# A change to a kernel

A Trainium2 kernel in raw Bass. Each change is traced through the code before it is run; then its result is given, and at the end why.

## The inputs

From the reference program:

~~~python
D_MODEL = 1024
BATCH = 1
SEQ = 512
DEPTH = 2
DEC_BATCH = 1
DEC_SEQ = 64
PAST_LEN = 512
CHUNK = 64
Q_BLOCK = 128
N_AB_LAYERS = (DEPTH + 1) // 2
N_MLA_LAYERS = DEPTH // 2
HEAD_DIM = 64
FOX_HEADS = 8
SB_HEADS = 8
FOX_W = FOX_HEADS * HEAD_DIM
SB_W = SB_HEADS * HEAD_DIM
AB_IN = 3 * FOX_W + FOX_HEADS + 3 * SB_W
AB_MIX = FOX_W + SB_W
FORGET_BIAS_INIT = 3.0
MLA_HEADS = 16
QK_NOPE = 64
QK_ROPE = 32
V_DIM = 64
Q_LORA = 384
KV_LORA = 256
MLA_DOWN = Q_LORA + KV_LORA + QK_ROPE
ROPE_BASE = 10000.0
N_GROUPS = 4
EXPERTS_PER_GROUP = 8
TOP_K_IN_GROUP = 2
EXPERT_HIDDEN = 256
DEEPNORM_ALPHA = (2 * DEPTH) ** 0.25
DEEPNORM_BETA = (8 * DEPTH) ** -0.25
LN_EPS = 1e-5
RMS_EPS = 1e-6
NEG_INF = -1e30
kernel_name = 'hybrid_fox_stickbreak_mla_hmoe_stream_step'
~~~

The reference program's inputs, by name, type and shape:

~~~text
x_prompt: float32 [1, 512, 1024]
x_sample: float32 [1, 64, 1024]
cache_fox_k: float32 [1, 1, 512, 8, 64]
cache_fox_v: float32 [1, 1, 512, 8, 64]
cache_fox_logf: float32 [1, 1, 512, 8]
cache_sb_k: float32 [1, 1, 512, 8, 64]
cache_sb_v: float32 [1, 1, 512, 8, 64]
cache_mla_ckv: float32 [1, 1, 512, 256]
cache_mla_krope: float32 [1, 1, 512, 32]
ab_w_in: float32 [1, 1024, 3080]
ab_b_forget: float32 [1, 8]
ab_w_out: float32 [1, 1024, 1024]
mla_w_down: float32 [1, 1024, 672]
mla_g_q: float32 [1, 384]
mla_g_kv: float32 [1, 256]
mla_w_uq: float32 [1, 384, 1536]
mla_w_ukv: float32 [1, 256, 2048]
mla_w_out: float32 [1, 1024, 1024]
moe_w_group: float32 [2, 1024, 4]
moe_b_group: float32 [2, 4]
moe_w_router: float32 [2, 4, 1024, 8]
moe_b_router: float32 [2, 4, 8]
moe_w_gate: float32 [2, 4, 8, 1024, 256]
moe_w_up: float32 [2, 4, 8, 1024, 256]
moe_w_down: float32 [2, 4, 8, 256, 1024]
ln_g: float32 [2, 2, 1024]
ln_b: float32 [2, 2, 1024]
~~~

## The kernel

This version passes the check below. Parts that the changes do not touch are left out, as marked.

~~~python
from contextlib import ExitStack
import concourse.bass as bass
from concourse import mybir
F32 = mybir.dt.float32
F32R = mybir.dt.float32r
I32 = mybir.dt.int32
U32 = mybir.dt.uint32
ALU = mybir.AluOpType
ACT = mybir.ActivationFunctionType
AX_X = mybir.AxisListType.X
P = 128
BANK = 512
D = 1024
J = D // P
SEQ, NEW, PAST = 512, 64, 512
T = SEQ + NEW
NT = 5
TP = NT * P
ROWS = [P, P, P, P, NEW]
KEYS = SEQ + PAST + NEW
NEW_AT = SEQ + PAST
VB = 9
KEY_RANGE = [(0, P), (0, 2 * P), (0, 3 * P), (0, 4 * P), (SEQ, KEYS)]
HD = 64
HEADS = 8
ROPE = 32
QW = HD + ROPE
Q_LORA, KV_LORA = 384, 256
JQ, JC = Q_LORA // P, KV_LORA // P
DOWN = Q_LORA + KV_LORA + ROPE
GROUPS, PER_GROUP, NE = 4, 8, 32
EH = 256
JE = EH // P
CB = 64
RING = 4
DEEP = 6
TRIP = 2
XRING = 6
YRING = 4
FIRST = NE - TRIP
NB_MAX = NE + (2 * T) // CB
MORE = -(-T // CB) - 1
NB_TAB = -(-NB_MAX // RING) * RING + RING
ALPHA = 4.0 ** 0.25
LN_EPS, RMS_EPS = 1e-5, 1e-6
NEG = -1e30
FAR = 1e6
UNITS = 2 * NT
BLOCKS_OF = [1, 2, 3, 4, 5]
# ... lines 50 to 56 stand in the diff
        eng.wait_ge(sem, count)
    eng.sem_inc(passed, 1)
class Steps:
    def __init__(self, eng, sem, base=0, passed=None):
        self.eng, self.sem, self.base, self.n, self.passed = eng, sem, base, 0, passed
    def then(self, ins):
        self.n += 1
        ins.then_inc(self.sem, 1)
        self.eng.wait_ge(self.sem, self.base + self.n)
        if self.passed is not None:
            self.eng.sem_inc(self.passed, 1)
class Core:
    def __init__(self, nc, ctx, dram):
        self.nc, self.ctx = nc, ctx
        self.x_rows = dram["x_rows"]
        self.x_t = dram["x_t"]
        self.w_ab = dram["w_ab"]
        self.w_f = dram["w_f"]
        self.b_f = dram["b_f"]
        self.logf_past = dram["logf_past"]
        self.k_past = dram["k_past"]
        self.v_past = dram["v_past"]
        self.w_out = dram["w_out"]
        self.w_latent_d = dram["w_latent"]
        self.w_rope_d = dram["w_rope"]
        self.g_q = dram["g_q"]
        self.g_kv = dram["g_kv"]
# ... lines 84 to 107 left out
        def sb(name, shape, dt=F32):
            return ctx.enter_context(nc.sbuf_tensor(name, shape, dt))
        self.psum = ctx.enter_context(nc.psum_tensor("psum", [P, 8, BANK], F32))
        self.passed = ctx.enter_context(nc.semaphore("passed"))
# ... lines 112 to 116 left out
        self.sb = sb
# ... lines 118 to 122 left out
        self.logits = sb("logits", [P, NT, GROUPS + NE])
# ... lines 124 to 153 left out
def banks(k, first, count):
    return k.psum[:, first:first + count, :].rearrange("p b n -> p (b n)")
class Gates:
    def __init__(self, k):
# ... lines 158 to 180 left out
        self.z = banks(k, 0, 2)[0:HEADS, 0:T]
        self.trans = banks(k, 2, 1)
# ... lines 183 to 191 left out
    def store(self, sp):
# ... lines 193 to 197 left out
        sp.dma_start(k.o_logf_s.rearrange("a b t h -> (a b t) h"), self.tok[0:NEW, 4, :]).then_inc(self.out, 16)
        sp.wait_ge(self.out, 48)
    def fill(self, pool):
# ... lines 201 to 205 left out
        for n, (dst, value) in enumerate(((k.half[:], -0.5), (self.ones, 1.0), (k.cum_tok[NEW:P, 4, :], 0.0))):
# ... lines 207 to 219 left out
        step(pool.memset(k.beyond[NEW:P, 4:5], 1000.0))
# ... lines 221 to 227 left out
        step(pool.memset(k.slot_id[NEW:P, :, 4], 0.0))
# ... lines 229 to 277 left out
    def copy_turned(self, dve):
        dve.wait_ge(self.tok_t, 1)
        dve.wait_ge(self.filled, 5)
        for n, dst in enumerate((self.tok, self.k.cum_tok)):
            at = n * NT * HEADS
            self.nc.vector.tensor_copy(dst[:, 0:4, :], self.trans[:, at:at + 4 * HEADS].rearrange("p (t h) -> p t h", h=HEADS)).then_inc(self.tok_e, 1)
            self.nc.vector.tensor_copy(dst[0:NEW, 4, :], self.trans[0:NEW, at + 4 * HEADS:at + 5 * HEADS]).then_inc(self.tok_e, 1)
# ... lines 285 to 290 left out
def attend(k, mla, m, gates=None):
    nc, passed = k.nc, k.passed
    PAIRS, SB_PAIRS = 8, 4
    tag = "mla" if mla else "ab"
    with ExitStack() as c:
        sb = lambda n, s, d=F32: c.enter_context(nc.sbuf_tensor(f"{tag}_{n}", s, d))
# ... lines 297 to 300 left out
        probsT = sb("probsT", [P, 2, 2, 5, P])
# ... lines 302 to 313 left out
            room = k.xT[:, :, :].rearrange("p j n -> p (j n)")
            cumk = [[room[:, (2 * a + h) * KEYS:(2 * a + h + 1) * KEYS] for h in range(2)] for a in range(2)]
            qh = [[sb(f"q{a}{h}", [P, T]) for h in range(2)] for a in range(2)]
            kT = [sb(f"kT{a}", [P, KEYS]) for a in range(2)]
            kh = [[kT[a], kT[a]] for a in range(2)]
            vT = sb("vT", [P, T])
            k_tok = sb("k_tok", [P, NT, P])
            bias = sb("bias", [P, ROOM])
            rest = bias
            cumq = sb("cumq", [P, 2, NT])
            ones = sb("ones", [P, T])
        if mla:
            names = ("zeroed projected proj_act proj_dve scores_ready scored probs_ready probsT_ready "
                     "probsT_used o_ready o_done dve_step rot_step roped evened")
        else:
            names = ("zeroed hi0 hi1 hi2 lo0 lo1 lo2 kp_in0 kp_in1 vp_in0 vp_in1 cumk_in0 cumk_in1 cumq_ready projected proj_act proj_dve k_out v_out "
                     "scores_ready scored bias_ready bias_step probs_ready probsT_ready probsT_used o_ready o_done "
                     "dve_step act_step soft_ready masked rest_done logit_ready evened")
        s = {n: sem(n) for n in names.split()}
        s.update({f"w{n}_in": w_in for n, w_in in enumerate(m["w_in"] if mla else k.wp_in)})
        n_zeroed = 5 if mla else 8
        STEPS = 6 if mla else 5
        before_evened = 0 if mla else UNITS * SB_PAIRS
        slot = lambda u: banks(k, SCORE_BANK[u], 2 if u // 2 == NT - 1 else 1)
        def at_unit(a, u):
            h, t = u % 2, u // 2
            at = h * (EVEN + ODD) + (EVEN if t % 2 else 0)
# ... lines 341 to 347 stand in the diff
        by_half = lambda a: a.rearrange("p (b n) -> p b n", b=2)
        def of_parity(each, p, par):
            return p * (each // 2) + (each - par * (each // 2))
        def each_pair(eng, pair):
            if mla:
                with eng.Fori(0, PAIRS // 2 - 1) as i:
                    pair(2 * i, 0, "mla", True)
                    pair(2 * i + 1, 1, "mla", True)
                pair(PAIRS - 2, 0, "mla", True)
                pair(PAIRS - 1, 1, "mla", False)
                return
            with eng.Fori(0, SB_PAIRS // 2) as i:
                pair(2 * i, 0, "sb", True)
                pair(2 * i + 1, 1, "sb", True)
            for p in range(SB_PAIRS, PAIRS):
                pair(p, p % 2, "fox", p + 1 < PAIRS)
        def steps_after(after, u):
            return [name for name in after if after[name] == u]
        with nc.Block() as block:
            @block.sync
            def _(sp):
                row = lambda a, at: a[bass.ds(at, 1), :, :].rearrange("a p n -> p (a n)")
                def load_w(p, n):
                    if mla:
                        hold(sp, passed, (s["projected"], STEPS * p))
                        sp.dma_start(wq[:], row(k.w_uq, p)).then_inc(s["w0_in"], 16)
                        sp.dma_start(wkv[:], row(k.w_ukv, p)).then_inc(s["w1_in"], 16)
# ... lines 375 to 377 left out
                def load_past(p, par, fox):
# ... lines 379 to 382 left out
                    if fox:
                        fox_p = p - SB_PAIRS
                        if fox_p >= 2:
                            hold(sp, passed, (s["bias_ready"], UNITS * (fox_p - 1)))
                        for h in range(2):
                            sp.dma_start(cumk[par][h], k.cum_d[bass.ds(2 * fox_p + h, 1), :].to_broadcast([P, KEYS])).then_inc(s[f"cumk_in{par}"], 16)
                def store(p, par, kind, kv):
# ... lines 390 to 393 left out
                    full, new = (v_all[par][:, 0:4, :], v_all[par][0:NEW, 8, :]) if kv else (k_tok[:, 0:4, :], k_tok[0:NEW, 4, :])
                    out = s["v_out"] if kv else s["k_out"]
                    sp.dma_start(o_p.rearrange("(t p) c -> p t c", p=P)[:, :, bass.ds(at * P, P)], full).then_inc(out, 16)
# ... lines 397 to 419 left out
                else:
# ... lines 421 to 431 left out
                    sp.wait_ge(s["probsT_ready"], UNITS * PAIRS)
# ... lines 433 to 436 left out
            def _(pe):
# ... lines 438 to 461 left out
                def project_mla(p, par, step):
                    order = list(MLA_AFTER).index(step)
                    more = {"q": [(s["w0_in"], 16 * (p + 1))], "k": [], "q4": [(s["w1_in"], 16 * (p + 1))], "v": [],
                            "t4": [(s["roped"], p + 1)], "t": []}[step]
                    banks_free(p, order, *more)
                    group = lambda dst, pairs: [nc.tensor.matmul(dst, a, b, start=(n == 0), stop=(n == len(pairs) - 1)) for n, (a, b) in enumerate(pairs)][-1]
                    q_tile = lambda t: [(m["cqT"][:, j, t * P:t * P + ROWS[t]], wq[:, j, :]) for j in range(JQ)]
                    k_part = lambda lo, hi: [(wkv[:, j, 0:P], m["ckvT"][:, j, lo:hi]) for j in range(JC)]
                    v_block = lambda b, rows: [(m["ckvT"][:, j, b * P:b * P + rows], wkv[:, j, P:2 * P]) for j in range(JC)]
                    turn = lambda dst, h, t: nc.tensor.transpose(dst, q_tok[0:ROWS[t], t, h, :], k.ident[0:ROWS[t], 0:ROWS[t]])
                    if step == "q":
                        for t in range(4):
                            last = group(k.psum[:, 6 + t // 2, (t % 2) * 2 * QW:(t % 2 + 1) * 2 * QW], q_tile(t))
                    elif step == "q4":
                        group(proj[0:NEW, 0:2 * QW], q_tile(4))
                        last = group(proj[:, BANK:BANK + NEW], k_part(NEW_AT, KEYS))
                    elif step == "k":
                        group(proj[:, 0:BANK], k_part(0, BANK))
                        last = group(proj[:, BANK:2 * BANK], k_part(BANK, 2 * BANK))
                    elif step == "v":
                        for b in range(8):
                            last = group(proj[:, b * P:(b + 1) * P], v_block(b, P))
                    elif step == "t4":
                        group(proj[0:NEW, 0:P], v_block(8, NEW))
                        for h in range(2):
                            last = turn(proj[0:QW, BANK + h * NEW:BANK + (h + 1) * NEW], h, 4)
                    else:
                        for h in range(2):
                            for t in range(4):
# ... lines 491 to 504 stand in the diff
                    if width > BANK:
                        last = nc.tensor.matmul(slot(u)[0:rows, BANK:width], q, key[:, BANK:width], start=True, stop=True)
                    last.then_inc(s["scores_ready"], 1)
# ... lines 508 to 517 stand in the diff
                    rows = ROWS[t]
                    n = NT * p + t
                    hold(pe, passed, (s["probsT_used"], UNITS * p + 2 * t + 2), (s["o_done"], n), *([(s[f"vp_in{par}"], of_parity(16, p, par))] if t == 4 and not mla else []))
                    first_block = 0 if t < 4 else 4
                    for b in range(BLOCKS_OF[t]):
                        for h in range(2):
                            last = nc.tensor.matmul(bank_o[h * HD:(h + 1) * HD, 0:rows], v_all[par][:, first_block + b, h * HD:(h + 1) * HD],
                                                    probsT[:, t % 2, h, b, 0:rows], start=(b == 0), stop=(b == BLOCKS_OF[t] - 1))
                    last.then_inc(s["o_ready"], 1)
                def pair(p, par, kind, more):
# ... lines 528 to 543 stand in the diff
                for step in after:
                    project(0, 0, step)
                    if step == "v1":
                        gates.turn(pe)
                if not mla:
                    pe.wait_ge(gates.tok_e, 4)
                each_pair(pe, pair)
            copied = list(MLA_AFTER) if mla else ["q1", "k1", "kt", "v1", "vt"]
            after_of = MLA_AFTER if mla else AB_AFTER
            def splits(split, p, par, u):
                if mla:
                    return
                last = lambda ahead: isinstance(p, int) and p + ahead >= PAIRS
                if u == 1 and not last(1):
                    split(p + 1, 1 - par, 2)
                if u == 4 and not last(2):
                    split(p + 2, par, 0)
                if u == 8 and not last(2):
                    split(p + 2, par, 1)
            def first_copies(split, copy_out, gates_part):
                if not mla:
                    split(0, 0, 0)
                    split(0, 0, 1)
                    gates_part()
                for step in copied:
                    copy_out(0, 0, step)
                    if not mla:
                        {"q1": lambda: split(0, 0, 2), "k1": lambda: split(1, 1, 0), "v1": lambda: split(1, 1, 1)}.get(step, lambda: None)()
            @block.scalar
            def _(act):
# ... lines 574 to 577 left out
                copy = lambda dst, src, scale=1.0: nc.scalar.activation(dst, src, ACT.Copy, scale=scale)
                def copy_out(p, par, step):
# ... lines 580 to 586 left out
                    if mla:
                        last = {
                            "q": lambda: copy(q_tok[:, 0:2, :, :].rearrange("p t h c -> p (t h c)"), proj[:, 0:4 * QW]),
                            "q4": lambda: copy(q_tok[0:NEW, 4, :, :].rearrange("p h c -> p (h c)"), proj[0:NEW, 0:2 * QW]),
                            "k": lambda: copy(kh[par][0][0:HD, 0:NEW_AT], proj[0:HD, :]),
                            "v": lambda: copy(v_all[par][:, 0:4, :].rearrange("p b c -> p (b c)"), proj[:, 0:BANK]),
                            "t4": lambda: copy(v_all[par][0:NEW, 8, :], proj[0:NEW, 0:P]),
                            "t": lambda: copy(qh[par][0][:, 0:SEQ], proj[0:QW, 0:BANK]),
                        }[step]()
                    else:
                        last = {
                            "q1": lambda: copy(by_half(qh[par][0][0:HD, :]), halves[0:HD], HD ** -0.5),
                            "k1": lambda: copy(kT[par][:, 0:HT], halves[:, 0, :]),
                            "kt": lambda: copy(k_tok[:, 0:4, :].rearrange("p t c -> p (t c)"), proj[:, 0:BANK]),
                            "v1": lambda: copy(vT[:, 0:HT], halves[:, 0, :]),
                            "vt": lambda: copy(v_all[par][:, 0:4, :].rearrange("p t c -> p (t c)"), proj[:, 0:BANK]),
                        }[step]()
                    last.then_inc(s["proj_act"], 1)
                def split(p, par, n):
                    used = STEPS * (p - 1) + (2, 4)[n] if n < 2 else STEPS * p + 1
                    waits = [] if isinstance(p, int) and p == 0 and n < 2 else [(s["projected"], used)]
                    hold(act, passed, (s[f"w{n}_in"], 16 * (p + 1)), *waits)
                    split_hi(nc, w_hi[(par + n) % 2][:], wp[n][:]).then_inc(s[f"hi{n}"], 1)
                def soften(p, u):
                    _, t, rows, _, width = unit_of(u)
                    n = UNITS * p + u
                    z, r = slot(u)[0:rows, 0:width], at_unit(rest, u)[0:rows]
                    steps = Steps(act, s["act_step"], base=2 * n, passed=passed)
                    hold(act, passed, (s["scores_ready"], n + 1), room_free(s["scored"], p, u))
                    steps.then(nc.scalar.activation(r, z, ACT.Abs))
                    steps.then(nc.scalar.activation(r, r, ACT.Exp, scale=-1.0))
                    nc.scalar.activation(r, r, ACT.Ln, bias=1.0).then_inc(s["soft_ready"], 1)
                def exponent(p, u, kind):
                    _, t, rows, _, width = unit_of(u)
                    n = UNITS * p + u
                    ready = (s["logit_ready"], n + 1) if kind == "sb" else (s["scored"], n + 1)
                    hold(act, passed, ready, room_free(s["probsT_ready"], p, u))
                    if kind == "sb":
                        nc.scalar.activation(at_unit(probs, u)[0:rows], at_unit(score, u)[0:rows], ACT.Exp).then_inc(s["probs_ready"], 1)
                    else:
                        nc.scalar.activation(at_unit(probs, u)[0:rows], at_unit(score, u)[0:rows], ACT.Exp, scale=-1.0,
                                             bias=small[0:rows, u % NT, 0:1], accum_out=small[0:rows, u % NT, 1:2]).then_inc(s["probs_ready"], 1)
                def turn_out(p, u):
                    h, t, rows, _, _ = unit_of(u)
# ... lines 631 to 639 stand in the diff
                        for step in copied if more else []:
# ... lines 641 to 657 stand in the diff
                each_pair(act, pair)
            @block.vector
            def _(dve):
                v = nc.vector
                if mla:
                    v.memset(q_tok[NEW:P, 4, :, :], 0.0).then_inc(s["zeroed"], 1)
                    v.memset(small[:], 0.0).then_inc(s["zeroed"], 1)
                else:
                    for a in range(2):
                        v.memset(qh[a][0][HD:P, :], 0.0).then_inc(s["zeroed"], 1)
                        v.memset(qh[a][1][0:HD, :], 0.0).then_inc(s["zeroed"], 1)
                    v.memset(ones[:], 1.0).then_inc(s["zeroed"], 1)
                for a in range(2):
                    v.memset(v_all[a][NEW:P, 8, :], 0.0).then_inc(s["zeroed"], 1)
                v.memset(probsT[:, :, :, 4, :], 0.0).then_inc(s["zeroed"], 1)
                dve.wait_ge(s["zeroed"], n_zeroed)
                if not mla:
                    gates.split_x_lo(dve)
                def rotate(p):
                    steps = Steps(dve, s["rot_step"], base=p, passed=passed)
                    half = ROPE // 2
                    x1, x2 = q_tok[:, :, :, HD:HD + half], q_tok[:, :, :, HD + half:QW]
                    both = lambda a: a.unsqueeze(2).to_broadcast([P, NT, 2, half])
                    hold(dve, passed, (s["proj_act"], STEPS * p + 2), (s["proj_dve"], STEPS * p + 2))
                    v.tensor_tensor(rot[:, 0], x1, both(m["cos"][:]), ALU.mult)
                    v.tensor_tensor(rot[:, 1], x2, both(m["sin"][:]), ALU.mult)
# ... lines 684 to 687 left out
                def copy_out(p, par, step):
# ... lines 689 to 695 left out
                    if mla:
                        def q4():
                            v.tensor_copy(kh[par][0][0:HD, NEW_AT:KEYS], proj[0:HD, BANK:BANK + NEW])
                            return v.tensor_copy(kh[par][1][0:HD, NEW_AT:KEYS], proj[HD:P, BANK:BANK + NEW])
                        def t4():
                            v.tensor_copy(qh[par][0][:, SEQ:T], proj[0:QW, BANK:BANK + NEW])
                            return v.tensor_copy(qh[par][1][:, SEQ:T], proj[0:QW, BANK + NEW:BANK + 2 * NEW])
# ... lines 703 to 710 left out
                    else:
# ... lines 712 to 714 left out
                        last = {
                            "q1": lambda: v.tensor_scalar(by_half(qh[par][1][HD:P, :]), halves[HD:P], HD ** -0.5, None, ALU.mult),
                            "k1": k1,
                            "kt": lambda: v.tensor_copy(k_tok[0:NEW, 4, :], proj[0:NEW, BANK:BANK + P]),
                            "v1": lambda: v.tensor_copy(vT[:, HT:T], halves[:, 1, :]),
                            "vt": lambda: v.tensor_copy(v_all[par][0:NEW, 8, :], proj[0:NEW, BANK:BANK + P]),
# ... lines 721 to 727 left out
                def logits(p, u, kind):
                    _, t, rows, _, width = unit_of(u)
                    n = UNITS * p + u
                    hold(dve, passed, (s["scores_ready"], n + 1), *([(s["bias_ready"], n + 1 - UNITS * SB_PAIRS)] if kind == "fox" else []),
                         room_free(s["probs_ready"], p, u))
                    add = at_unit(bias, u)[0:rows] if kind == "fox" else m["mask"][0:rows, m["mask_width"][t] - width:m["mask_width"][t]]
                    v.tensor_tensor_reduce(out=at_unit(score, u)[0:rows], in0=slot(u)[0:rows, 0:width], in1=add,
                                           scale=-1.0 if kind == "fox" else -float(QW) ** -0.5, scalar=3e38, op0=ALU.add, op1=ALU.min,
                                           accum_out=small[0:rows, u % NT, 0:1]).then_inc(s["scored"], 1)
                def softplus(p, u):
                    _, t, rows, _, width = unit_of(u)
                    n = UNITS * p + u
                    hold(dve, passed, (s["soft_ready"], n + 1), room_free(s["probs_ready"], p, u))
                    v.scalar_tensor_tensor(at_unit(score, u)[0:rows], slot(u)[0:rows, 0:width], 0.0,
                                           at_unit(rest, u)[0:rows], ALU.max, ALU.add).then_inc(s["rest_done"], 1)
                def stick(p, u):
                    _, t, rows, _, width = unit_of(u)
                    n = UNITS * p + u
                    hold(dve, passed, (s["masked"], n + 1))
                    steps = Steps(dve, s["dve_step"], base=n, passed=passed)
                    steps.then(v.tensor_tensor_scan(at_unit(rest, u)[0:rows][:, ::-1], ones[0:rows, 0:width],
                                                    at_unit(score, u)[0:rows][:, ::-1], 0.0, ALU.mult, ALU.add))
                    v.tensor_tensor(at_unit(score, u)[0:rows], slot(u)[0:rows, 0:width], at_unit(rest, u)[0:rows],
                                    ALU.subtract).then_inc(s["scored"], 1)
                def even(p, u):
                    _, t, rows, _, _ = unit_of(u)
                    n = UNITS * p + u
                    steps = Steps(dve, s["dve_step"], base=n, passed=passed)
                    hold(dve, passed, (s["probs_ready"], n + 1))
                    steps.then(v.reciprocal(small[0:rows, u % NT, 2:3], small[0:rows, u % NT, 1:2]))
                    v.tensor_scalar(at_unit(probs, u)[0:rows], at_unit(probs, u)[0:rows], small[0:rows, u % NT, 2:3], None, ALU.mult).then_inc(s["evened"], 1)
                def finish(p, t, kind):
                    rows = ROWS[t]
                    place = {"sb": p + PAIRS - SB_PAIRS, "fox": p - SB_PAIRS, "mla": p}[kind]
                    hold(dve, passed, (s["o_ready"], NT * p + t + 1))
                    v.tensor_copy(mixT[:, bass.ds(place * TP + t * P, rows)], bank_o[:, 0:rows]).then_inc(s["o_done"], 1)
                def pair(p, par, kind, more):
                    def copies(u):
                        for step in copied if more else []:
# ... lines 767 to 773 stand in the diff
                    else:
                        if kind == "fox":
                            fox_p = p - SB_PAIRS
                            if fox_p:
                                hold(dve, passed, (s["bias_ready"], UNITS * fox_p))
# ... lines 779 to 802 stand in the diff
                each_pair(dve, pair)
            if not mla:
                @block.gpsimd
                def _(pool):
                    gates.fill(pool)
                    pool.wait_ge(s["zeroed"], n_zeroed)
                    fills = {x: pool.to_reg(x) for x in (NEG, 0.0)}
                    def decay(p, par, u):
                        h, t, rows, lo, width = unit_of(u)
                        n = UNITS * p + u
                        fox_p = p - SB_PAIRS
                        steps = Steps(pool, s["bias_step"], base=UNITS * fox_p + u, passed=passed)
                        hold(pool, passed, *([(s[f"cumk_in{par}"], of_parity(32, fox_p, par)), (s["cumq_ready"], fox_p + 1)] if u == 0 else []),
                             room_free(s["scored"], p, u))
                        steps.then(pool.tensor_scalar(at_unit(bias, u)[0:rows], cumk[par][h][0:rows, lo:lo + width], -1.0,
                                                      cumq[0:rows, h, t:t + 1], ALU.mult, ALU.add))
                        d = at_unit(bias, u)[0:rows, width - rows:width]
                        pool.affine_select(out=d, in_=d, compare_op=ALU.is_ge, fill=fills[NEG], base=0, pattern=[[-1, rows]],
                                           channel_multiplier=1).then_inc(s["bias_ready"], 1)
                    def cut(p, u, src, fill, done):
                        _, t, rows, _, width = unit_of(u)
                        hold(pool, passed, (s[src], UNITS * p + u + 1))
                        d = at_unit(score, u)[0:rows, width - rows:width]
                        pool.affine_select(out=d, in_=d, compare_op=ALU.is_gt, fill=fills[fill], base=0, pattern=[[-1, rows]],
                                           channel_multiplier=1).then_inc(s[done], 1)
                    def pair(p, par, kind, more):
                        if kind == "fox":
# ... lines 830 to 836 stand in the diff
                        for u in range(2, UNITS):
                            cut(p, u, "scored", NEG, "logit_ready")
                            if u + 1 < UNITS:
                                cut(p, u + 1, "rest_done", 0.0, "masked")
                    each_pair(pool, pair)
def load_gate_up(k, sp, layer, expert, gu_in, parts):
    row, at = k.w_gate_up[layer, bass.ds(expert, 1)].rearrange("a p n -> p (a n)"), 0
    for part in parts:
        wide = part.shape[1] * 2 * EH
        sp.dma_start(part.rearrange("p j n -> p (j n)"), row[:, at:at + wide]).then_inc(gu_in, 16)
        at += wide
def gate_up_tile(parts, j):
    for part in parts:
        if j < part.shape[1]:
            return part[:, j, :]
        j -= part.shape[1]
def load_down(k, sp, layer, expert, dn_in, dn):
    sp.dma_start(dn.rearrange("p j n -> p (j n)"), k.w_down[layer, bass.ds(expert, 1)].rearrange("a p n -> p (a n)")).then_inc(dn_in, 16)
def prefetch_w_out(k, sp, layer, halves):
    for h in halves:
        sp.dma_start(k.w_gu[h][0].rearrange("p j n -> p (j n)"), k.w_out[layer, h]).then_inc(k.w_out_in[layer][h], 16)
def prefetch_gate_up(k, sp, layer, slots):
    for n in slots:
        load_gate_up(k, sp, layer, n, k.gu_in[layer][n], k.w_gu[n])
def prefetch_down(k, sp, layer, slots):
    for n in slots:
        load_down(k, sp, layer, n, k.dn_in[layer][n], k.w_dn[n])
def mix_out(k, tag, layer):
    nc = k.nc
    with ExitStack() as c:
        sb = lambda n, s, d=F32: c.enter_context(nc.sbuf_tensor(f"{tag}_{n}", s, d))
# ... lines 868 to 879 left out
        xtr = banks(k, 2, 2)
        y = lambda t: banks(k, 4 + 2 * (t % 2), 2)
        lg = banks(k, 0, 1)
# ... lines 883 to 889 left out
        with nc.Block() as block:
            @block.sync
            def _(sp):
                if layer == 0:
                    sp.dma_start(k.x[:, 0:4, :], k.x_rows[0:SEQ, :].rearrange("(t p) d -> p t d", p=P)).then_inc(p_in, 16)
                    sp.dma_start(k.x[0:NEW, 4, :], k.x_rows[SEQ:T, :]).then_inc(p_in, 16)
# ... lines 896 to 906 left out
            def _(pe):
# ... lines 908 to 931 left out
                def logits(t):
                    pe.wait_ge(xt_act, t + 1)
                    pe.wait_ge(xt_dve, t + 1)
                    if t == 0:
                        pe.wait_ge(pad, 1)
                        pe.wait_ge(p_in, n_p)
                    else:
                        pe.wait_ge(logit_done, t)
                    for j in range(J):
                        last = nc.tensor.matmul(lg[:, 0:GROUPS + NE], k.xT[:, j, t * P:(t + 1) * P], wr[:, j, :],
                                                start=(j == 0), stop=(j == J - 1))
                    last.then_inc(logit_mm, 1)
                for t in range(NT):
# ... lines 945 to 947 left out
                    if t >= 2:
                        logits(t - 2)
                logits(NT - 2)
                turn_x(NT - 1)
                logits(NT - 1)
            @block.scalar
            def _(act):
                def copy(tr, t, done):
                    nc.scalar.activation(k.xT[:, 0:4, t * P:t * P + ROWS[t]], tr[:, 0:BANK].rearrange("p (j q) -> p j q", q=P)[:, :, 0:ROWS[t]],
                                         ACT.Copy).then_inc(done, 1)
# ... lines 958 to 967 left out
                for t in range(NT):
                    if t + 2 < NT:
                        copy_mix(t + 2)
                    if t >= 1:
                        act.wait_ge(xt_ready, t)
                        copy(xtr, t - 1, xt_act)
                act.wait_ge(xt_ready, NT)
                copy(xtr, NT - 1, xt_act)
            @block.vector
            def _(dve):
                def copy(tr, t, done):
                    nc.vector.tensor_copy(k.xT[:, 4:8, t * P:t * P + ROWS[t]],
                                          tr[:, BANK:].rearrange("p (j q) -> p j q", q=P)[:, :, 0:ROWS[t]]).then_inc(done, 1)
# ... lines 981 to 986 left out
                def copy_x(t):
                    dve.wait_ge(xt_ready, t + 1)
                    copy(xtr, t, xt_dve)
                def add_bias(t):
                    dve.wait_ge(logit_mm, t + 1)
                    nc.vector.tensor_tensor(k.logits[:, t, :], lg[:, 0:GROUPS + NE], br[:], ALU.add).then_inc(logit_done, 1)
# ... lines 993 to 1024 left out
        last = nc.vector.bn_stats(stats[0:r, t % 2, h, :], x[:, h * BANK:(h + 1) * BANK])
# ... lines 1026 to 1037 left out
def route(k, tag, layer, r):
    nc = k.nc
    NX = NB_TAB - NE
    with ExitStack() as c:
        sb = lambda n, s, d=F32: c.enter_context(nc.sbuf_tensor(f"{tag}_{n}", s, d))
# ... lines 1043 to 1059 left out
        both = sb("both", [P, NT + 1, NE])
# ... lines 1061 to 1086 left out
        cum = banks(k, 0, 1)
        tot = cum[:, NT * NE:(NT + 1) * NE]
        lps = banks(k, 2, 1)
        with nc.Block() as block:
# ... lines 1091 to 1128 left out
            def _(dve):
                v = nc.vector
                steps = Steps(dve, steps_s)
                steps.then(v.tensor_copy(glog[:, :, 0:GROUPS], k.logits[:, :, 0:GROUPS]))
# ... lines 1133 to 1143 left out
                for t in range(NT):
                    last = v.tensor_tensor(elog[:, t, :].rearrange("p (g e) -> p g e", e=PER_GROUP),
                                           k.logits[:, t, GROUPS:].rearrange("p (g e) -> p g e", e=PER_GROUP),
# ... lines 1147 to 1225 left out
def experts(k, tag, layer, r):
    nc, passed = k.nc, k.passed
    with ExitStack() as c:
        sb = lambda n, s, d=F32: c.enter_context(nc.sbuf_tensor(f"{tag}_{n}", s, d))
# ... lines 1230 to 1247 left out
        gu = lambda s: banks(k, s, 1)
        y = lambda s: banks(k, 2 + s, 1)
        xtr = lambda s: banks(k, 4 + s, 1)
        htr = lambda s: banks(k, 6 + s, 1)
# ... lines 1252 to 1272 left out
        with nc.Block() as block:
# ... lines 1274 to 1301 left out
            def _(pool):
# ... lines 1303 to 1330 left out
                for b in range(FIRST):
                    if b + XRING < FIRST:
                        gather(b + XRING)
                    elif b + XRING < FIRST + TRIP:
# ... lines 1335 to 1435 left out
def combine(k, tag, layer, r, m=None):
    nc = k.nc
    half = ROPE // 2
    with ExitStack() as c:
        sb = lambda n, s, d=F32: c.enter_context(nc.sbuf_tensor(f"{tag}_{n}", s, d))
# ... lines 1441 to 1448 left out
        if m is not None:
# ... lines 1450 to 1455 left out
            xt_ready, xt_act, p_in, past_in, z_ready, squared, mean_done, inv_done, normed, turned, turned_q, turned_k, rot_step, filled = (
                sem(n) for n in ("xt_ready xt_act p_in past_in z_ready squared mean_done inv_done normed turned turned_q turned_k "
                                 "rot_step filled").split())
            xtr = banks(k, 0, 2)
            z = lambda t: banks(k, 2 + 2 * (t % 2), 2)
            tr = banks(k, 6, 2)
        with nc.Block() as block:
            @block.sync
            def _(sp):
# ... lines 1465 to 1492 left out
                sp.dma_start(k.o_ckv_s.rearrange("a b t c -> (a b t) c"), ckv[0:NEW, 4, :]).then_inc(m["latents_out"], 16)
                sp.dma_start(k.o_kr_p.rearrange("a b (t p) c -> p (a b t) c", p=P), kr[:, 0:4, :]).then_inc(m["latents_out"], 16)
                sp.dma_start(k.o_kr_s.rearrange("a b t c -> (a b t) c"), kr[0:NEW, 4, :]).then_inc(m["latents_out"], 16)
                sp.wait_ge(past_in, 80)
            @block.vector
            def _(dve):
# ... lines 1499 to 1528 left out
                def norm(t):
# ... lines 1530 to 1546 left out
                    if t >= 2:
                        dve.wait_ge(turned, t - 1)
# ... lines 1549 to 1551 left out
                def copy_k(t):
                    rows = ROWS[t]
                    at = NEW_AT if t == 4 else t * P
                    dve.wait_ge(turned, t + 1)
# ... lines 1556 to 1607 left out
            def _(act):
# ... lines 1609 to 1638 left out
                def copy_q(t):
                    rows = ROWS[t]
                    act.wait_ge(turned, t + 1)
# ... lines 1642 to 1657 left out
            if m is not None:
                @block.tensor
                def _(pe):
# ... lines 1661 to 1679 left out
                    def turn(t):
# ... lines 1681 to 1689 left out
                        nc.tensor.transpose(tr[0:ROPE, BANK + 2 * P:BANK + 2 * P + rows], kr[0:rows, t, :], k.ident[0:rows, 0:rows]).then_inc(turned, 1)
# ... lines 1691 to 1699 left out
    sb = lambda n, s, d=F32: k.ctx.enter_context(k.nc.sbuf_tensor(f"moe{layer}_{n}", s, d))
# ... lines 1701 to 1743 left out
_OUTS = [
    ("o_y_p", (1, SEQ, D)), ("o_y_s", (1, NEW, D)),
# ... lines 1746 to 1748 left out
    ("o_fk_s", (1, 1, NEW, HEADS, HD)), ("o_fv_s", (1, 1, NEW, HEADS, HD)), ("o_logf_s", (1, 1, NEW, HEADS)),
    ("o_sk_s", (1, 1, NEW, HEADS, HD)), ("o_sv_s", (1, 1, NEW, HEADS, HD)),
    ("o_ckv_s", (1, 1, NEW, KV_LORA)), ("o_kr_s", (1, 1, NEW, ROPE)),
]
def _laid_out(np, a):
# ... lines 1754 to 1774 left out
    pos = np.concatenate([np.arange(SEQ), PAST + np.arange(NEW), np.zeros(TP - T)]).astype(np.float32)
# ... lines 1776 to 1801 left out
    rows = lambda n: dram[n].rearrange("a b t h d -> (a b t) (h d)")
# ... lines 1803 to 1807 left out
~~~

## The check

Each version is built for the chip and then run in the instruction-level simulator with its race detector on. The run must end, and the outputs must be finite and agree with the reference within bounds. A version can fail by a data race, a semaphore race, a deadlock, NaN or inf, wrong values, a read of memory that it has not written, or a refusal by the build. The simulator fills memory that was never written with NaN and refuses most reads of bytes that still belong to an earlier tile.

## Change 1, to the kernel above

~~~diff
--- before.py
+++ after.py
@@ -50,7 +50,7 @@
 WIDTH = [hi - lo for lo, hi in KEY_RANGE]
 EVEN, ODD = max(WIDTH[0::2]), max(WIDTH[1::2])
 ROOM = 2 * (EVEN + ODD)
-LEAD = 3
+SB_LEAD, LEAD = 3, 4
 SCORE_BANK = [0, 1, 2, 3, 0, 1, 2, 3, 0, 2]
 def hold(eng, passed, *counts):
     for sem, count in counts:
@@ -341,7 +341,8 @@
             return a[:, at:at + WIDTH[t]]
         def room_free(sem, p, u):
             return (sem, UNITS * p + u - 3 if u >= 4 else UNITS * p)
-        bank_t, bank_o = banks(k, 4, 1), banks(k, 5, 1)
+        bank_o = banks(k, 5, 1)
+        turned = lambda u: banks(k, 5, 1)[:, P:] if u % 2 and u != 7 else banks(k, 4, 1)
         proj = banks(k, 6, 2)
         HT = T // 2
         halves = proj.rearrange("p (b n) -> p b n", b=2)[:, :, 0:HT]
@@ -491,14 +492,15 @@
                                 last = turn(proj[0:QW, h * BANK + t * P:h * BANK + (t + 1) * P], h, t)
                     last.then_inc(s["projected"], 1)
                 project, after = (project_mla, MLA_AFTER) if mla else (project_ab, AB_AFTER)
-                def scores(p, par, u):
+                def scores(p, par, u, lead):
                     h, t, rows, lo, width = unit_of(u)
                     n = UNITS * p + u
                     if u == 0:
                         hold(pe, passed, (s["proj_act"], STEPS * (p + 1)), (s["proj_dve"], STEPS * (p + 1)),
                              *([] if mla else [(s[f"kp_in{par}"], of_parity(16, p, par))]))
-                    elif u >= LEAD:
-                        hold(pe, passed, (s["scored"], n - LEAD + (2 if u == UNITS - 1 else 1)))
+                    elif u >= lead:
+                        used = u - 3 + (u % 2) if u >= UNITS - 2 else u - 4
+                        hold(pe, passed, (s["scored"], n - u + max(used, u - lead) + 1))
                     q = qh[par][h][0:QW, t * P:t * P + rows] if mla else qh[par][h][:, t * P:t * P + rows]
                     key = kh[par][h][0:QW, lo:lo + width] if mla else kh[par][h][:, lo:lo + width]
                     last = nc.tensor.matmul(slot(u)[0:rows, 0:min(width, BANK)], q, key[:, 0:min(width, BANK)], start=True, stop=True)
@@ -508,10 +510,11 @@
                 def turn(p, u, kind):
                     _, t, rows, _, _ = unit_of(u)
                     n = UNITS * p + u
-                    hold(pe, passed, (s["probs_ready"], n + 1) if kind == "sb" else (s["evened"], n + 1 - before_evened), (s["probsT_used"], n))
+                    hold(pe, passed, (s["probs_ready"], n + 1) if kind == "sb" else (s["evened"], n + 1 - before_evened),
+                         (s["probsT_used"], n if u in (0, 7, 8) else n - 1))
                     for b in range(BLOCKS_OF[t]):
                         wide = NEW if b == 4 else P
-                        last = nc.tensor.transpose(bank_t[0:wide, b * rows:(b + 1) * rows],
+                        last = nc.tensor.transpose(turned(u)[0:wide, b * rows:(b + 1) * rows],
                                                    at_unit(probs, u)[0:rows, b * P:b * P + wide], k.ident[0:rows, 0:rows])
                     last.then_inc(s["probsT_ready"], 1)
                 def values(p, par, t):
@@ -528,16 +531,18 @@
                     def projections(u):
                         for step in steps_after(after, u) if more else []:
                             project(p + 1, 1 - par, step)
-                    for u in range(LEAD):
-                        scores(p, par, u)
+                    lead = SB_LEAD if kind == "sb" else LEAD
+                    for u in range(lead):
+                        scores(p, par, u, lead)
                     projections(-1)
                     for u in range(UNITS):
                         turn(p, u, kind)
-                        if u + LEAD < UNITS:
-                            scores(p, par, u + LEAD)
+                        if u >= 2 and u % 2 == 0:
+                            values(p, par, u // 2 - 1)
+                        if u + lead < UNITS:
+                            scores(p, par, u + lead, lead)
                         projections(u)
-                        if u % 2:
-                            values(p, par, u // 2)
+                    values(p, par, NT - 1)
                 pe.wait_ge(s["zeroed"], n_zeroed)
                 if not mla:
                     gates.products(pe)
@@ -631,9 +636,9 @@
                     n = UNITS * p + u
                     hold(act, passed, (s["probsT_ready"], n + 1), (s["o_ready"], NT * p + t - 1 if t >= 2 else NT * p))
                     full = min(BLOCKS_OF[t], 4)
-                    last = copy(probsT[:, t % 2, h, 0:full, 0:rows], bank_t[:, 0:full * rows].rearrange("p (b q) -> p b q", q=rows))
+                    last = copy(probsT[:, t % 2, h, 0:full, 0:rows], turned(u)[:, 0:full * rows].rearrange("p (b q) -> p b q", q=rows))
                     if t == 4:
-                        last = copy(probsT[0:NEW, t % 2, h, 4, 0:NEW], bank_t[0:NEW, 4 * NEW:5 * NEW])
+                        last = copy(probsT[0:NEW, t % 2, h, 4, 0:NEW], turned(u)[0:NEW, 4 * NEW:5 * NEW])
                     last.then_inc(s["probsT_used"], 1)
                 def pair(p, par, kind, more):
                     def copies(u):
@@ -641,17 +646,18 @@
                             if after_of[step] == u:
                                 copy_out(p + 1, 1 - par, step)
                     if kind == "sb":
-                        for u in range(LEAD):
+                        for u in range(SB_LEAD):
                             soften(p, u)
-                    exponent(p, 0, kind)
-                    exponent(p, 1, kind)
+                    lead = (SB_LEAD if kind == "sb" else LEAD) - 1
+                    for u in range(lead):
+                        exponent(p, u, kind)
                     copies(-1)
                     for u in range(UNITS):
                         turn_out(p, u)
-                        if kind == "sb" and u + LEAD < UNITS:
-                            soften(p, u + LEAD)
-                        if u + 2 < UNITS:
-                            exponent(p, u + 2, kind)
+                        if kind == "sb" and u + SB_LEAD < UNITS:
+                            soften(p, u + SB_LEAD)
+                        if u + lead < UNITS:
+                            exponent(p, u + lead, kind)
                         copies(u)
                         splits(split, p, par, u)
                 first_copies(split, copy_out, lambda: gates.logs(act))
@@ -767,7 +773,7 @@
                             if after_of[step] == u:
                                 copy_out(p + 1, 1 - par, step)
                     if kind == "sb":
-                        for u in range(LEAD):
+                        for u in range(SB_LEAD):
                             softplus(p, u)
                         stick(p, 0)
                         stick(p, 1)
@@ -779,24 +785,27 @@
                             for h in range(2):
                                 last = v.tensor_copy(cumq[:, h, :].unsqueeze(2), k.cum_tok[:, :, bass.ds(2 * fox_p + h, 1)])
                             last.then_inc(s["cumq_ready"], 1)
-                        logits(p, 0, kind)
-                        logits(p, 1, kind)
+                        for u in range(LEAD - 1):
+                            logits(p, u, kind)
                         even(p, 0)
+                        even(p, 1)
                     copies(-1)
                     for u in range(UNITS):
-                        if u + 2 < UNITS:
-                            if kind == "sb":
+                        if kind == "sb":
+                            if u + 2 < UNITS:
                                 stick(p, u + 2)
-                            else:
-                                logits(p, u + 2, kind)
-                        if kind == "sb" and u + LEAD < UNITS:
-                            softplus(p, u + LEAD)
-                        if kind != "sb" and u + 1 < UNITS:
-                            even(p, u + 1)
-                        if u % 2:
-                            finish(p, u // 2, kind)
+                            if u + SB_LEAD < UNITS:
+                                softplus(p, u + SB_LEAD)
+                        else:
+                            if u + LEAD - 1 < UNITS:
+                                logits(p, u + LEAD - 1, kind)
+                            if u + 2 < UNITS:
+                                even(p, u + 2)
+                        if u >= 2 and u % 2 == 0:
+                            finish(p, u // 2 - 1, kind)
                         copies(u)
                         splits(split, p, par, u)
+                    finish(p, NT - 1, kind)
                 first_copies(split, copy_out, lambda: gates.sums(dve))
                 if not mla:
                     gates.copy_turned(dve)
@@ -830,7 +839,7 @@
                             for u in range(UNITS):
                                 decay(p, par, u)
                             return
-                        for u in range(LEAD):
+                        for u in range(SB_LEAD):
                             cut(p, u, "rest_done", 0.0, "masked")
                         cut(p, 0, "scored", NEG, "logit_ready")
                         cut(p, 1, "scored", NEG, "logit_ready")
~~~

### Trace

1. The hunks, in order.
- Constants: `SB_LEAD` = 3, `LEAD` = 4.
- `bank_t` becomes `turned(u)`: bank 5 columns 128 to 512 for u = 1, 3, 5, 9, bank 4 for u = 0, 2, 4, 6, 7, 8. `bank_o` stays bank 5.
- `scores`: takes `lead`, new count on `scored`; banks from `SCORE_BANK`.
- `turn`: waits `probsT_used` n for u in (0, 7, 8), else n - 1; writes `turned(u)`.
- PE `pair`: `values(t)` moves from u = 2t+1 to u = 2t+2, `values(4)` after the loop.
- `turn_out` reads `turned(u)`.
- ACT `pair`: `exponent` runs 2 ahead (sb) or 3 ahead (fox, mla).
- DVE `pair`: `logits` 3 ahead, `even` 2 ahead, `finish(t)` at u = 2t+2, `finish(4)` after the loop.
- Pool: `LEAD` renamed to `SB_LEAD`, value still 3.

2. Does `turned(u)` fit? The columns written are blocks × rows: u = 1: 128; u = 3: 256; u = 5: 384; u = 9: 5 × 64 = 320. The slice `[:, P:]` has 384. u = 7 needs 512 and goes to bank 4. `bank_o[.., 0:rows]` uses columns 0 to 128, so the bytes are disjoint. `turn` writes each slice before `turn_out`, which waits `probsT_ready` n + 1. No access leaves the bank.

3. Reuse of the score banks. The wait is `n - u + max(used, u - lead) + 1`.
- lead 3: u = 3 waits 1; u = 4 (bank 0) waits 2; u = 8 (banks 0, 1; used = 5) waits 6, covering units 4 and 5; u = 9 (banks 2, 3; used = 7) waits 8, covering units 6 and 7.
- lead 4: u = 4 waits 1 (unit 0, bank 0); u = 7 waits 4 (unit 3, bank 3); u = 8 waits max(5, 4) + 1 = 6; u = 9 waits 8.
- Units below `lead` of the next pair wait for nothing on `scored`, but PE has passed the hold of `turn(p, 9)` on `evened` or `probs_ready`, which lies downstream of `scored` for unit 9.
Every earlier reader of a score bank is covered.

4. ACT reads against PE transposes of the same region. `probsT_used` count c means `turn_out` of units 0 to c - 1 is complete. Bank 4: `turn(2)` waits 1 (unit 0), `turn(4)` waits 3 (unit 2), `turn(7)` waits 7 (unit 6), `turn(8)` waits 8 (unit 7), `turn(0)` of the next pair waits 10. Bank 5: `turn(3)` waits 2 (unit 1), `turn(5)` waits 4 (unit 3), `turn(9)` waits 8, next `turn(1)` waits 10p (unit 9). `values(t)` waits `UNITS * p + 2 * t + 2`, so `values(0)` follows `turn_out(1)` and `values(1)` follows `turn_out(3)`. These pairs are ordered.

5. Accumulation bits in bank 5. The matmuls of one `values` group are issued together with no transpose between them, and the Trainium skill, "TensorE: Matmul & The Clock Gate", states that matmuls start and end in program order. A later transpose may clear bits but leaves the data of columns 0 to 128. The two heads write partitions 0 to 63 and 64 to 127, different quadrants. The sums are intact.

6. Bank 5 now has a third user: `v.tensor_copy(mixT[...], bank_o[:, 0:rows])` in `finish`, a DVE read over all 128 partitions, which increments `o_done`. Is `turn(3)` kept apart from `finish(0)`? First pair of the first call, kind "sb", p = 0:
- PE, u = 2: `turn(2)`, `values(0)` (`o_ready` becomes 1), `scores(5)`, projections. PE, u = 3: `turn(3)` writes bank 5 columns 128 to 384, partitions 0 to 127.
- Its hold: `probs_ready` ≥ 4 and `probsT_used` ≥ 2. There is no `o_done` in it; only `values` waits on `o_done`.
- `probs_ready` 4 comes from `exponent(3)`, issued at ACT u = 1, through `logit_ready` 4 and `scored` 4 from `stick(3)` at DVE u = 1.
- `scores(5)` waits `scored` ≥ max(1, 2) + 1 = 3.
- DVE, u = 2: `stick(4)`, `softplus(5)`, `finish(0)`, then `copies(2)`. `finish(0)` needs only `o_ready` ≥ 1.
All DVE events behind `turn(3)` come from u ≤ 1. The lines of `banks_free` and `AB_AFTER` are left out; the printed lines show no wait in a projection issued at PE u ≤ 2 that would put `turn(3)` behind `finish(0)`. In the last pair `more` is false and no projection is issued at all. So `finish(0)` and `turn(3)` both follow `values(0)` with nothing between them. The Trainium skill, "PSUM — Partial Sum Buffer", states that two engines on one bank and quadrant collide even at disjoint columns, and that guarding has to be by bank and quadrant. This is an unordered PE write and DVE read of bank 5.

7. The same gap elsewhere. `turn_out(3)` (t = 1) waits `probsT_ready` 4 and `o_ready` `NT * p` = 0, so the ACT read of bank 5 is also unordered with `finish(0)`; that page counts read against read. Middle trip, fox or mla: `turn(5)` waits `evened` for unit 5, from DVE u = 3, while `finish(1)` is at DVE u = 4. Last trips: `turn(9)` needs `even(9)` at u = 7, while `finish(3)` is at u = 8; next pair's `turn(1)` follows its own `even(1)` or `stick(1)`, which DVE issues after `finish(4)`, so that one is at least behind it in the queue. u = 7 uses bank 4 and is clear. Before the change bank 5 held `bank_o` alone and `(s["o_done"], n)` sufficed.

8. Deadlock with lead 4. `scores(8)` at PE u = 4 needs `logits(5)` at DVE u = 2, which needs `scores(5)` from PE u = 1. `scores(9)` at PE u = 5 needs `logits(7)` at DVE u = 4, behind `finish(0)` (PE u = 2) and `even(5)`, whose `exponent(5)` sits at ACT u = 2. `turn_out(4)` waits `o_ready` 1 (PE u = 2); `turn_out(8)` waits 3 (`values(2)`, PE u = 6). `values(1)` at PE u = 4 waits `o_done` 1 from DVE u = 2. `finish(t)` precedes `copies(u)` as `values` precedes `projections(u)`. Each pair still makes 10 unit increments and 5 of `o_ready` and `o_done`. The printed waits form no cycle.

9. SBUF rooms with the longer lead. Unit u shares its room with u - 4, and `room_free` waits u - 3, independent of lead. `small[:, u % NT]`: `logits(5)` overwrites column 0 of slot 0 after `probs_ready` 2, past `exponent(0)`; `exponent(5)` overwrites column 1 after `probsT_ready` 2, past `even(0)`. `probsT[:, t % 2]` keeps its `o_ready` wait. These hold.

10. Weighing. Shapes, counts, score banks and liveness close. What stays open is bank 5: `turn(3)` and `turn_out(3)` against `finish(0)`, repeated at u = 5 and u = 9. The missing order is structural, present on every schedule, and first met in pair 0 of the first `attend`. The bytes are disjoint, so values could survive if only addresses were compared; by bank it is a conflict. The forecast is a PSUM bank conflict reported as a data race.

Verdict before the run: it fails with a data race (chance of passing: 10 in 100).

### Result

The version failed with a data race.

~~~text
PsumBankConflict: PSUM bank conflict (core 0): DVE READ(psum) and the earlier PE WRITE(psum) both use PSUM bank 5, partitions 0-31, and nothing orders them: the earlier instruction is PE instruction #266 and engine DVE is only synchronized with PE instructions through #240.
Prior Instruction I-613 :  PE Matmult out=[dt.float32@psum_set+2816:[[4096, 128], [1, 128]]] in=[dt.float32@ident_set:[[128, 128], [1, 128]], dt.float32@w_gu1_set+3712:[[4096, 128], [1, 128]]] start_tensor_calc=True stop_tensor_calc=True is_transpose=True tile_size=(128, 128) tile_position=(0, 0)  update:S[ab_probsT_ready]++1
Current Instruction I-3509 : DVE TensorCopy out=[dt.float32@mix_set:R[DVE_tmp_3516][[5120, 128], [1, 128]]] in=[dt.float32@psum_set+2560:[[4096, 128], [1, 128]]]  update:S[ab_o_done]++1
~~~

## Trying a fix

Steps 6 and 7 found this fault. PE #266 writes `psum`+2816, bank 5 column 256: block 1 of `turn(3)`, via `turned(u)`. The DVE read at +2560 is `finish(0)`; DVE is synchronized only through #240. Every bank 5 `turn` must await `o_done`, which also orders `turn_out`.

~~~diff
--- before.py
+++ after.py
@@ -512,5 +512,6 @@
                     n = UNITS * p + u
                     hold(pe, passed, (s["probs_ready"], n + 1) if kind == "sb" else (s["evened"], n + 1 - before_evened),
-                         (s["probsT_used"], n if u in (0, 7, 8) else n - 1))
+                         (s["probsT_used"], n if u in (0, 7, 8) else n - 1),
+                         *([(s["o_done"], NT * p + t)] if u % 2 and u != 7 else []))
                     for b in range(BLOCKS_OF[t]):
                         wide = NEW if b == 4 else P
~~~

The counts past `NT * p` are 0, 1, 2 and 4 for u = 1, 3, 5 and 9, exactly the `finish` calls whose `values` PE has already issued. The next `finish` waits for `values`, which follows `turn_out`. The new risk is deadlock: DVE work ahead of each awaited `finish` needs only scores and transposes that PE issued earlier, so no printed cycle closes. Left-out store and projection lines remain the main uncertainty. Chance of passing: 88 in 100.

The patched version passed the check.

The pass confirms that the added waits on `o_done` close the reported conflict and that the run ends; the patched version was not run on a chip. It cures the fault and gives up the overlap of `turn(3)` with `finish(0)`, and likewise of `turn(5)` with `finish(1)` and of `turn(9)` with `finish(3)`. "Every" is too wide: for u = 1, `even(1)` or `stick(1)` already follows `finish(4)`. The forecast's "only" omits projections, which `copies(u)` needs. Keeping all transposes in bank 4, each again waiting for `probsT_used` n, would also remove the conflict, but it takes back the second transpose region.

## Why change 1 failed

The deciding rule comes from the Trainium skill, "PSUM — Partial Sum Buffer": two engines must be ordered per bank and quadrant, even on disjoint columns. Before the change, `values` was the only PE writer of bank 5 in the printed lines of `attend`, and its wait `(s["o_done"], n)` kept it behind `finish`. On a chip, by that page, an overlap raises a collision error and the reader mostly gets wrong data (not run).

The trace in hindsight. Step 6 decided it, and what it says of `turn(3)`, `finish(0)` and the missing `o_done` holds.

Step 6 could not see `banks_free` or `AB_AFTER`, and its remark on projections rested on those left-out lines. The message settles that they give no such order here. It also settles the doubt of step 10: for this PE write and DVE read in PSUM, the check compares bank and partitions, not bytes.

The further conflicts of step 7 were not reported in the failing run. In the patched version the same wait orders them: `turn_out` follows its `turn`, and the next `finish` follows `values`, which waits for `probsT_used`. The pass agrees, but no run tested u = 5 or u = 9 alone. It also bears out step 8 with the new waits in place: no deadlock appeared.

To carry over. When a change packs a second PSUM region into the free columns of an occupied bank, list every engine that touches that bank and find an order, through semaphores and the engines' queues, between each cross-engine pair of accesses that share a quadrant of it; disjoint columns give no protection.
